# A change to a kernel

A Trainium2 kernel in raw Bass. Each change is traced through the code before it is run; then its result is given, and at the end why.

## The inputs

From the reference program:

~~~python
D_MODEL = 1024
BATCH = 1
SEQ = 256
DEPTH = 2
HEAD_DIM = 64
FOX_HEADS = 6
DIL_KV_HEADS = 4
DIL_PATTERNS = ((128, 1), (512, 4), (2048, 16))
DIL_Q_HEADS = DIL_KV_HEADS * len(DIL_PATTERNS)
MOBA_HEADS = 6
MOBA_BLOCK = 256
MOBA_TOPK = 3
Q_BLOCK = 128
ROPE_THETA = 500000.0
ROPE_DIM = HEAD_DIM // 4
N_BRANCH = 3
D_FF = -(-(8 * D_MODEL) // (3 * 256)) * 256
LN_EPS = 1e-5
DN_ALPHA = (2 * DEPTH) ** 0.25
DN_BETA = (8 * DEPTH) ** -0.25
IN_SIZES = (FOX_HEADS * HEAD_DIM, FOX_HEADS * HEAD_DIM, FOX_HEADS * HEAD_DIM, FOX_HEADS,
            DIL_Q_HEADS * HEAD_DIM, DIL_KV_HEADS * HEAD_DIM, DIL_KV_HEADS * HEAD_DIM,
            MOBA_HEADS * HEAD_DIM, MOBA_HEADS * HEAD_DIM, MOBA_HEADS * HEAD_DIM,
            N_BRANCH * D_MODEL)
D_IN = sum(IN_SIZES)
kernel_name = 'hybrid_fox_dilated_moba_deepnorm'
_drawn_inputs = setup_inputs
def setup_inputs(seed: int = 0) -> dict:
    key = jax.random.key(seed)
    ks = jax.random.split(key, 20)
    f32 = jnp.float32
    in_scales = (1.0, 1.0, DN_BETA, 0.1, 1.0, 1.0, DN_BETA, 1.0, 1.0, DN_BETA, 1.0)
    col_scale = jnp.concatenate([jnp.full((n,), sc, f32) for n, sc in zip(IN_SIZES, in_scales)])
    wa = FOX_HEADS * HEAD_DIM
    wb = DIL_KV_HEADS * HEAD_DIM
    wc = MOBA_HEADS * HEAD_DIM
    nrm = lambda k, shp: jax.random.normal(k, shp, f32)
    return {
        'x': nrm(ks[0], (BATCH, SEQ, D_MODEL)),
        'ln_in_g': 1.0 + 0.02 * nrm(ks[1], (D_MODEL,)),
        'ln_in_b': 0.02 * nrm(ks[2], (D_MODEL,)),
        'w_in': nrm(ks[3], (DEPTH, D_MODEL, D_IN)) * D_MODEL ** -0.5 * col_scale,
        'b_f': jax.random.uniform(ks[4], (DEPTH, FOX_HEADS), f32, 2.0, 6.0),
        'w_pa': nrm(ks[5], (DEPTH, wa, D_MODEL)) * wa ** -0.5,
        'w_pb': nrm(ks[6], (DEPTH, wb, D_MODEL)) * wb ** -0.5,
        'w_pc': nrm(ks[7], (DEPTH, wc, D_MODEL)) * wc ** -0.5,
        'w_o': nrm(ks[8], (DEPTH, D_MODEL, D_MODEL)) * D_MODEL ** -0.5 * DN_BETA,
        'ln1_g': 1.0 + 0.02 * nrm(ks[9], (DEPTH, D_MODEL)),
        'ln1_b': 0.02 * nrm(ks[10], (DEPTH, D_MODEL)),
        'w_gate': nrm(ks[11], (DEPTH, D_MODEL, D_FF)) * D_MODEL ** -0.5,
        'w_up': nrm(ks[12], (DEPTH, D_MODEL, D_FF)) * D_MODEL ** -0.5,
        'w_down': nrm(ks[13], (DEPTH, D_FF, D_MODEL)) * D_FF ** -0.5 * DN_BETA,
        'ln2_g': 1.0 + 0.02 * nrm(ks[14], (DEPTH, D_MODEL)),
        'ln2_b': 0.02 * nrm(ks[15], (DEPTH, D_MODEL)),
    }
def setup_inputs(seed=0):
    import zlib
    import numpy as np
    out = dict(_drawn_inputs(seed))
    spreads = {}
    factors = {'b_f': 32.824}
    for name, (base, spread) in spreads.items():
        noise = np.random.default_rng([zlib.crc32(name.encode()), seed]).standard_normal(out[name].shape)
        drawn = base * np.exp(spread * noise) if base else spread * noise
        out[name] = __import__('jax').numpy.asarray(drawn.astype(out[name].dtype))
    for name, factor in factors.items():
        out[name] = (out[name] * factor).astype(out[name].dtype)
    return out
~~~

## The kernel

This version passes the check below. Parts that the changes do not touch are left out, as marked.

~~~python
import math
from contextlib import ExitStack
import concourse.bass as bass
from concourse import mybir
F32 = mybir.dt.float32
F32R = mybir.dt.float32r
I32 = mybir.dt.int32
ALU = mybir.AluOpType
ACT = mybir.ActivationFunctionType
P = 128
D_MODEL, SEQ, DEPTH = 1024, 256, 2
HEAD_DIM, ROPE_HALF = 64, 8
# ... lines 13 to 15 left out
GROUPS = len(DIL_PATTERNS)
# ... lines 17 to 20 left out
TT = SEQ // P
KT = D_MODEL // P
NW = 512
# ... lines 24 to 27 left out
QKV = [
# ... lines 29 to 36 left out
]
BRANCH_KT = [3, 2, 3]
BRANCH_HEADS = [FOX_HEADS, DIL_KV_HEADS, MOBA_HEADS]
# ... lines 40 to 45 stand in the diff
def layer_pieces(layer, w):
    def rows(m, k0, nk, c0, width):
        return m[layer, k0 * P:(k0 + nk) * P, c0:c0 + width].rearrange("(k p) n -> p k n", p=P)
# ... lines 49 to 53 left out
    for c, (c0, width, _) in enumerate(QKV):
        for half in range(2):
            piece(("qkv", c, half), [(rows(w["w_in"], 4 * half, 4, c0, width), 0, width)], 4, width)
    for b, name in enumerate(("w_pa", "w_pb", "w_pc")):
        for n in range(2):
            for half in range(2):
                c0 = GATE0 + b * D_MODEL + n * NW
# ... lines 61 to 63 left out
    for half in range(2):
# ... lines 65 to 67 left out
        for half in range(2):
# ... lines 69 to 85 left out
    def next(self, key):
        self.n[key] = self.n.get(key, 0) + 1
        return self.n[key]
def write_plan(orders, base):
    plan = []
    count = Counts()
# ... lines 92 to 95 left out
    def aux_bank():
        aux[0] += 1
        return bank(6 + aux[0] % 2)
    def turn(src, buf, k0, nk, t, dst, dst_k0, ready):
        use = aux_bank()
        plan.append(("turn", src, buf, k0, nk, t, dst, dst_k0, use, ready, count.next("turn")))
        return use
# ... lines 103 to 116 left out
    def mm(i, t, lhs, outs, frees, lhs_ready, full=()):
        while lo_waiting and lo_waiting[0] <= i:
            split_lo()
        split_lo()
        if freed[0]:
            freed[0] -= 1
            split_hi()
        plan.append(("mm", i, t, lhs, outs, frees and not full, lhs_ready, full))
        if frees:
            release[i] = ("filled", full[-1]) if full else ("used", count.next("used"))
            freed[0] += 1
# ... lines 128 to 159 left out
    for _ in range(HI_SLOTS - 2):
        split_hi()
    staged = [0]
    events = []
    for layer, order in enumerate(orders):
        at = {name: base[layer] + n for n, name in enumerate(order)}
        g0 = 3 * layer
        units = [(b, p, t) for b in range(3) for p in range(PAIRS[b]) for t in range(TT)]
        stage_of = {}
        tick_at = [0]
        def tick():
            k = tick_at[0]
            tick_at[0] += 1
            if 0 <= k - 1 < len(units) and stage_of[k - 1]["b"] == 1:
# ... lines 174 to 180 stand in the diff
                b, p, t = units[k]
                u = layer * len(units) + k
# ... lines 183 to 219 stand in the diff
                f()
        def qkv_done(c, t, use):
            segs = []
            col = 0
            for kind, b, first, width in QKV[c][2]:
                segs.append((kind, b, first, col, width))
                col += width
            ev = None
# ... lines 228 to 236 stand in the diff
                ev["prev"] = events[-1 - STAGES] if len(events) > STAGES else None
                def turn_qk(ev=ev):
                    ev["bank"] = aux_bank()
# ... lines 240 to 248 stand in the diff
                        plan.append(("forget_sum", layer, aux_bank()))
                    attend(c > 3)
                    flush()
# ... lines 252 to 273 left out
        for c in range(2, len(QKV)):
            use = [bank(2 * (c % 2) + t) for t in range(TT)]
            for half in range(2):
# ... lines 277 to 290 stand in the diff
                        attend(True)
                        flush()
        def turn_merged(n, t):
            turned["m", n, t] = turn("merged", 0, 4 * n, 4, t, "act", 4 * n, ("merge", merged_done[n, t]))
        def proj(b):
            for n in range(2):
                for t in range(TT):
# ... lines 298 to 304 stand in the diff
                        merged_done[n, t] = count.next("merge")
                    attend(True)
            if b == 2:
# ... lines 308 to 311 left out
        wo_use = {}
        for t in range(TT):
            wo_use[t] = [bank(2 * n + t) for n in range(2)]
            for half in range(2):
# ... lines 316 to 322 stand in the diff
            if t:
                turn_x(0, 1)
            statistics({t: wo_use[t]}, 2)
            if t == 0:
                scale(t)
        hid = {}
        def gu_bank():
# ... lines 330 to 336 stand in the diff
                plan.append(("hidden", c, t, use, count.next("hid")))
        def turn_hid(c, t):
            turned["h", c, t] = turn("hid", c % 2, 0, 2, t, "y", 2 * (c % 3), ("bank", hid[c, t]))
        down_use = {t: None for t in range(TT)}
        def down(c, t, frees):
# ... lines 342 to 348 stand in the diff
            for c in range(2):
                use = gu_bank()
# ... lines 351 to 391 left out
    layer, second = (j - 1) // 2, (j - 1) % 2
    name = "ln2" if second else "ln1"
    return d[name + "_g"][layer], d[name + "_b"][layer]
def trunk(nc, d):
    orders, pieces, base = [], [], []
    for layer in range(DEPTH):
# ... lines 398 to 402 left out
    with ExitStack() as ctx:
        def sb(name, shape, dtype=F32):
            return ctx.enter_context(nc.sbuf_tensor(name, shape, dtype))
        def sem(name):
            return ctx.enter_context(nc.semaphore(name))
        bank = [ctx.enter_context(nc.psum_tensor(f"bank{b}", [P, 512], F32)) for b in range(8)]
# ... lines 409 to 411 left out
        x = [sb(f"x{t}", [P, D_MODEL]) for t in range(TT)]
        hi = {n: sb(n + "_hi", [P, k, SEQ], F32R) for n, k in
# ... lines 414 to 430 stand in the diff
        cum_row = sb("cum_row", [P, SEQ], F32R)
        pick = sb("pick", [P, FOX_HEADS], F32R)
        neg_max = sb("neg_max", [P, 8])
        denom = sb("denom", [P, 8])
        rdenom = sb("rdenom", [P, 8])
# ... lines 436 to 451 left out
        col = 0
# ... lines 453 to 456 left out
        ident = table(P)
# ... lines 458 to 463 left out
        filled = [sem(f"filled{b}") for b in range(8)]
        drained = [sem(f"drained{b}") for b in range(8)]
# ... lines 466 to 470 left out
        exp_done = sem("exp_done")
        summed = sem("summed")
        silu_done = sem("silu_done")
        merge_done = sem("merge_done")
        x_ready = sem("x_ready")
        x_loaded = [sem(f"x_loaded{t}") for t in range(TT)]
        gb_loaded = sem("gb_loaded")
        ident_loaded = sem("ident_loaded")
        tables_loaded = sem("tables_loaded")
        neg_abs_ready = sem("neg_abs_ready")
        log_ready = sem("log_ready")
        logf_ready = sem("logf_ready")
        logf_hi_done = sem("logf_hi_done")
# ... lines 484 to 489 stand in the diff
        pool_own = sem("pool_own")
        out_done = sem("out_done")
        raw_count, so_far = [], [0] * RAW_SLOTS
        for i, (transfers, _, _) in enumerate(pieces):
            so_far[i % RAW_SLOTS] += 16 * len(transfers)
            raw_count.append(so_far[i % RAW_SLOTS])
        def weights(ring, i, n_rows):
            _, nk, cols = pieces[i]
            return ring[i % n_rows][:, 0:nk * cols]
# ... lines 499 to 511 stand in the diff
            def load_gain_bias(j):
                g, b = norm_params(d, j)
                if j % 2:
                    b_pt, n_pt = last_probs
                    sp.wait_ge(filled[b_pt], n_pt)
# ... lines 517 to 561 left out
        def _(pool):
            own = 0
            def link(ins):
                nonlocal own
                own += 1
                ins.then_inc(pool_own, 1)
                pool.wait_ge(pool_own, own)
            for part in (logf_hi, logf_lo):
# ... lines 570 to 578 stand in the diff
                        "p (h d) -> p h d", d=HEAD_DIM)[:, :, 0:2 * ROPE_HALF].rearrange(
                        "p h (a i) -> p h a i", a=2)
# ... lines 581 to 587 stand in the diff
                    pool.tensor_tensor(v[:, :, 1, :], rc[:, :, 1, :], rs[:, :, 0, :], ALU.add).then_inc(roped, 1)
                    pool.wait_ge(roped, ev["rope_n"])
                elif step[0] == "sum":
                    u = step[1]
                    w, pr = u["w"], both_probs[u["t"]]
                    pool.wait_ge(exp_done, 2 * u["u"] + 2)
                    link(pool.tensor_tensor(pr[:, :, 0:w], pr[:, :, 0:w], pr[:, :, w:2 * w], ALU.add))
                    pool.tensor_tensor(pr[:, :, 0:w], pr[:, :, 0:w], pr[:, :, 2 * w:3 * w],
                                       ALU.add).then_inc(summed, 1)
        @block.scalar
        def _(act):
            own = 0
            def link(ins):
                nonlocal own
                own += 1
                ins.then_inc(act_own, 1)
                act.wait_ge(act_own, own)
            for step in PLAN:
                kind = step[0]
                if kind == "hi":
                    i = step[1]
                    act.wait_ge(raw_full[i % RAW_SLOTS], raw_count[i])
                    if i >= HI_SLOTS:
                        how, r = step[2]
                        if how == "filled":
                            act.wait_ge(filled[r[0]], r[1])
                        else:
                            act.wait_ge(piece_used, r)
                    act.copy(weights(w_hi, i, HI_SLOTS), weights(raw, i, RAW_SLOTS)).then_inc(hi_done, 1)
                elif kind == "turn":
                    _, src, buf, k0, nk, t, dst, dk, (b, n), _, idx = step
                    act.wait_ge(filled[b], n)
# ... lines 620 to 626 stand in the diff
                        if what == "qk":
                            if ev["prev"] is not None:
                                pb_, pn = ev["prev"]["bank"]
# ... lines 630 to 645 stand in the diff
                    act.wait_ge(filled[b], n)
                    act.copy(cum_row[:, :], bank[b][:, 0:SEQ]).then_inc(cum_hi_done, 1)
                elif kind == "forget":
                    _, layer, _ = step
                    act.wait_ge(neg_abs_ready, layer + 1)
# ... lines 651 to 661 left out
                elif kind == "scores" and not (step[1]["b"] == 1 and step[1]["t"]) or kind == "scores2":
                    u = step[1]
                    for e, (b, n) in enumerate(u["s2"] or u["s"]):
                        slot = 2 * (u["u"] % 4) + e
                        pr = prob[u["t"]][e][:, 0:(GROUPS if u["b"] == 1 else 1) * u["w"]]
                        act.wait_ge(drained[b], n)
                        act.activation(pr, pr, ACT.Exp, bias=neg_max[:, slot:slot + 1], scale=-1.0,
                                       accum_out=denom[:, slot:slot + 1]).then_inc(exp_done, 1)
                elif kind == "turn_p":
# ... lines 671 to 677 stand in the diff
                    if last_merge is not None:
                        act.wait_ge(merge_done, last_merge)
                    act.activation(act_fn[2 * nh + t][:, :], bank[b][:, :], ACT.Tanh, scale=0.5).then_inc(drained[b], 1)
                elif kind == "hidden":
                    _, c, t, (b, n), _ = step
                    act.wait_ge(filled[b], n)
# ... lines 684 to 686 left out
        def _(dve):
# ... lines 688 to 694 left out
            def link(ins):
                mark(ins)
                settle()
            for step in PLAN:
# ... lines 699 to 704 left out
                elif kind == "turn":
                    _, src, buf, k0, nk, t, dst, dk, (b, n), _, idx = step
                    dve.wait_ge(turn_hi, idx)
                    dve.tensor_tensor(lo[dst][:, dk:dk + nk, t * P:(t + 1) * P], group_view(bank[b], nk, P),
                                      hi[dst][:, dk:dk + nk, t * P:(t + 1) * P].bitcast(F32),
                                      ALU.subtract).then_inc(drained[b], 1)
                elif kind == "turn_qk":
                    ev = step[1]
# ... lines 713 to 725 stand in the diff
                    dve.scalar_tensor_tensor(out=f_neg_abs[:, :, :], in0=f_in[:, :, :], scalar=-1.0, in1=f_in[:, :, :],
                                             op0=ALU.mult, op1=ALU.min).then_inc(neg_abs_ready, 1)
                    dve.wait_ge(log_ready, layer + 1)
                    link(dve.scalar_tensor_tensor(out=neg_logf[:, :, :], in0=f_in[:, :, :], scalar=0.0,
                                                  in1=f_exp[:, :, :], op0=ALU.min, op1=ALU.subtract))
                    dve.tensor_scalar(neg_logf[:, :, :], neg_logf[:, :, :], -1.0 / SCALE, None,
                                      ALU.mult).then_inc(logf_ready, 1)
                    dve.wait_ge(logf_hi_done, layer + 1)
# ... lines 734 to 737 left out
                elif kind == "forget_sum":
                    _, layer, (b, n) = step
                    dve.wait_ge(cum_hi_done, layer + 1)
                    for r in (32, 96):
                        ins = dve.tensor_tensor(cum_row[r:r + 32, :], bank[b][r:r + 32, 0:SEQ],
                                                cum_row[r:r + 32, :].bitcast(F32), ALU.subtract)
                    ins.then_inc(drained[b], 1)
                elif kind == "scores":
                    u = step[1]
                    t, w, k0 = u["t"], u["w"], SEQ - u["w"]
                    for e, (b, n) in enumerate(u["s"]):
# ... lines 749 to 752 left out
                        if u["b"] == 1:
                            first = GROUPS if t == 0 else 2
# ... lines 755 to 760 left out
                elif kind == "scores2":
                    u = step[1]
                    w = u["w"]
                    for e, (b, n) in enumerate(u["s2"]):
                        slot = 2 * (u["u"] % 4) + e
                        pr = prob[u["t"]][e]
                        nm = neg_max[:, slot:slot + 1]
                        dve.wait_ge(drained[b], n - 1)
                        dve.wait_ge(filled[b], n)
# ... lines 770 to 785 stand in the diff
                    out = merged[t][:, nh * NW:(nh + 1) * NW]
                    sig = act_fn[2 * nh + t][:, :]
                    if br == 0:
                        dve.scalar_tensor_tensor(out=out, in0=sig, scalar=1.0, in1=bank[b][:, :],
                                                 op0=ALU.add, op1=ALU.mult).then_inc(drained[b], 1)
                    else:
                        dve.scalar_tensor_tensor(out=sig, in0=sig, scalar=1.0, in1=bank[b][:, :],
                                                 op0=ALU.add, op1=ALU.mult).then_inc(drained[b], 1)
# ... lines 794 to 851 left out
        def _(pe):
            def take(use):
                b, n = use
                if n > 1:
                    pe.wait_ge(drained[b], n - 1)
                return bank[b], filled[b]
            cum_use = {}
            pe.wait_ge(ident_loaded, 16)
# ... lines 860 to 866 stand in the diff
                    wh = weights(w_hi, i, HI_SLOTS).rearrange("p (k n) -> p k n", k=nk)
                    wl = weights(w_lo, i, HI_SLOTS).rearrange("p (k n) -> p k n", k=nk)
                    for use, _, _, start, _ in outs:
# ... lines 870 to 878 stand in the diff
                                                stop=stop and k == nk - 1 and p == 2)
                        if use in full:
                            ins.then_inc(filled[use[0]], 1)
                    if frees:
                        ins.then_inc(piece_used, 1)
                elif kind == "turn":
# ... lines 885 to 887 left out
                    else:
                        pe.wait_ge({"x": x_ready, "merge": merge_done}[what], r)
                    out, done = take(use)
                    for k in range(nk):
                        ins = pe.transpose(out[:, k * P:(k + 1) * P], source(src, buf, k0 + k, t), ident)
                    ins.then_inc(done, 1)
                elif kind == "turn_qk":
                    ev = step[1]
# ... lines 896 to 902 stand in the diff
                                           stage[ev["e"] % STAGES][:, k * P:(k + 1) * P], ident)
                    ins.then_inc(done, 1)
                elif kind == "forget_sum":
                    _, layer, use = step
                    cum_use[layer] = use
                    pe.wait_ge(logf_lo_done, layer + 1)
                    out, done = take(use)
                    for p, part in enumerate((logf_hi, logf_lo)):
                        pe.matmul(out[:, 0:SEQ], part[:, 0, :], upper_r[:, :], start=p == 0, stop=False)
                    for p, part in enumerate((logf_hi, logf_lo)):
# ... lines 913 to 925 stand in the diff
                    groups = [0]
                    if br == 1:
                        groups = [2] if kind == "scores2" else [0, 1] if t else [0, 1, 2]
                    for gi in groups:
                        off = 0 if kind == "scores2" else gi * w
                        q = pair + gi * PAIRS[1]
# ... lines 932 to 939 stand in the diff
                    if br == 0:
                        for e, (b, n) in enumerate(uses):
                            rows, h = slice(e * HEAD_DIM, (e + 1) * HEAD_DIM), 2 * pair + e
                            pe.matmul(bank[b][:, 0:w], pick[rows, h:h + 1].broadcast_to([HEAD_DIM, P]),
# ... lines 944 to 973 stand in the diff
    row = np.arange(P)[:, None]
    col = np.arange(SEQ)[None, :]
    f32 = np.float32
    ident = np.eye(P, dtype=f32)
# ... lines 978 to 987 left out
    return np.ascontiguousarray(np.concatenate(parts, axis=1).astype(f32))
_INS = ["x", "ln_in_g", "ln_in_b", "w_in", "b_f", "w_pa", "w_pb", "w_pc", "w_o", "ln1_g", "ln1_b",
        "w_gate", "w_up", "w_down", "ln2_g", "ln2_b"]
def kernel(**inputs):
# ... lines 992 to 998 stand in the diff
        if name == "x":
            a = a.reshape(SEQ, D_MODEL)
# ... lines 1001 to 1008 left out
~~~

## The check

Each version is built for the chip and then run in the instruction-level simulator with its race detector on. The run must end, and the outputs must be finite and agree with the reference within bounds. A version can fail by a data race, a semaphore race, a deadlock, NaN or inf, wrong values, a read of memory that it has not written, or a refusal by the build. The simulator fills memory that was never written with NaN and refuses most reads of bytes that still belong to an earlier tile. The race detector takes semaphore waits and drains, with what follows from them, as order. Queue order serves between TensorE's matmuls and transposes, except in the row-tile case below; on another engine it does not order a compute instruction's write after an earlier compute instruction's read, whatever the distance. It also counts as data races, when nothing orders them, two engines on one PSUM bank and 32-partition quadrant, reads included; two matmuls from different row tiles of one tiling mode into one bank and quadrant; and two Pool instructions in which different Q7 cores both read or both write the same 16 partitions, the cores being counted from each operand's start partition. A wait on an engine's compute instruction covers its earlier compute instructions. Most reads of SBUF or PSUM bytes last written under another tensor's name are refused, padding included.

## Change 1, to the kernel above

~~~diff
--- before.py
+++ after.py
@@ -40,6 +40,8 @@
 K_PAIR = [3, 6, 3]
 HI_SLOTS, RAW_SLOTS = 5, 3
 PAIRS = [h // 2 for h in BRANCH_HEADS]
+ACT_SLOTS = [[0, 1, 2, 3], [4, 5, 6, 7]]
+Y_SLOTS = [[0, 1, 2], [3, 4], [5, 0, 1]]
 HELD = 3
 STAGES = 2
 FFN_CHUNKS = D_FF // 256
@@ -174,7 +176,7 @@
                 plan.append(("sum", stage_of[k - 1]))
             if 0 <= k - 2 < len(units):
                 d = stage_of[k - 2]
-                d["pt"] = aux_bank()
+                d["pt"], d["pt_n"] = aux_bank(), count.next("pt")
                 d["last"] = k - 2 == len(units) - 1
                 plan.append(("turn_p", d))
             if k < len(units):
@@ -183,37 +185,31 @@
                 stage_of[k] = dict(b=b, p=p, t=t, s=[bank(4), bank(5)], u=u, w=(t + 1) * P,
                                    sum_n=count.next("sum") if b == 1 else 0, s2=None)
                 stage_of[k]["qk"] = qk_last[b]
-                plan.append(("scores", stage_of[k], g0 + b, layer))
+                plan.append(("scores", stage_of[k], layer))
         def half_tick():
             k = tick_at[0] - 1
             if 0 <= k < len(units) and stage_of[k]["b"] == 1 and stage_of[k]["t"]:
                 stage_of[k]["s2"] = [bank(4), bank(5)]
-                plan.append(("scores2", stage_of[k], g0 + 1))
-            if 0 <= k - 2 < len(units):
+                plan.append(("scores2", stage_of[k]))
+            if 0 <= k - 1 < len(units):
+                plan.append(("weigh", stage_of[k - 1]))
+            if 0 <= k - 2 < len(units) and stage_of[k - 2]["t"] == TT - 1:
                 d = stage_of[k - 2]
                 d["o"] = aux_bank()
-                plan.append(("values", d, g0 + d["b"]))
-                if d["p"] == PAIRS[d["b"]] - 1:
-                    last_y[d["b"], d["t"]] = d["o"]
-                    y_due.append((d["b"], d["t"]))
-        y_due = []
-        last_y = {}
+                plan.append(("values", d, count.next("values")))
+                for t in range(TT):
+                    y_turned[d["b"], t] = d["o"]
         qk_last = {}
         y_turned = {}
         later = []
         mid = [False]
         def attend(ticks):
-            due = y_due[:1]
-            del y_due[:1]
             if ticks and mid[0]:
                 half_tick()
                 mid[0] = False
             elif ticks and tick_at[0] < len(units) + 2:
                 tick()
                 mid[0] = True
-            for b, t in due:
-                y_turned[b, t] = turn("y", 0, 0, BRANCH_KT[b], t, "y", 3 * ((g0 + b) % 2),
-                                      ("bank", last_y[b, t]))
         def flush():
             todo, later[:] = list(later), []
             for f in todo:
@@ -228,9 +224,13 @@
             for kind, b, first, col, width in segs:
                 if kind == "qk":
                     staged[0] += 1
-                    ev = dict(e=staged[0], b=b, pair=first, np=width // P, t=t, rope=b > 0, g=g0 + b, col=col)
-            plan.append(("spread", layer, c, t, use, segs, ev, g0))
+                    ev = dict(e=staged[0], b=b, pair=first, np=width // P, t=t, rope=b > 0)
+            v_n = count.next("v") if any(seg[0] == "v" for seg in segs) else 0
+            plan.append(("spread", c, t, use, segs, ev, v_n))
+            if c == 2:
+                forget_from[0] = v_n
             if ev is not None:
+                ev["staged"] = ("v", v_n) if v_n else ("bank", use)
                 ev["rope_n"] = count.next("rope") if ev["rope"] else 0
                 ev["use"] = use
                 events.append(ev)
@@ -240,9 +240,10 @@
                     qk_last[ev["b"]] = ev["bank"]
                     plan.append(("turn_qk", ev))
                 later.append(turn_qk)
+        forget_from = [0]
         def qkv(c, t, halves, use, frees, tick_too):
             for half in halves:
-                mm(at[("qkv", c, half)], t, ("act", 4 * half), [(use, 0, QKV[c][1], half == 0, half == 1)],
+                mm(at[("qkv", c, half)], t, ("act", ACT_SLOTS[half]), [(use, 0, QKV[c][1], half == 0, half == 1)],
                    frees, turned[t, half], (use,) if half else ())
                 if tick_too and not (half == 1):
                     if c == 3 and t == TT - 1:
@@ -277,14 +278,14 @@
                 for t in range(TT):
                     qkv(c, t, (half,), use[t], t == TT - 1, c > 2)
             if c == 2:
-                plan.append(("forget", layer, use[TT - 1]))
+                plan.append(("forget", layer, forget_from[0]))
         merged_done = {}
         def gates(b):
             for n in range(2):
                 use = [bank(2 * n + t) for t in range(TT)]
                 for half in range(2):
                     for t in range(TT):
-                        mm(at[("gate", b, n, half)], t, ("act", 4 * half), [(use[t], 0, NW, half == 0, half == 1)],
+                        mm(at[("gate", b, n, half)], t, ("act", ACT_SLOTS[half]), [(use[t], 0, NW, half == 0, half == 1)],
                            t == TT - 1, turned[t, half], (use[t],) if half else ())
                         if half:
                             plan.append(("gate", n, t, use[t], merged_done.get((n, t)) if b == 2 else None))
@@ -298,7 +299,7 @@
                     use = bank(2 * n + t)
                     if (b, n, t) == (2, 1, 0):
                         turn_merged(0, 0)
-                    mm(at[("proj", b, n)], t, ("y", 3 * ((g0 + b) % 2)), [(use, 0, NW, True, True)],
+                    mm(at[("proj", b, n)], t, ("y", Y_SLOTS[b]), [(use, 0, NW, True, True)],
                        t == TT - 1, y_turned[b, t], (use,))
                     plan.append(("merge", b, n, t, use))
                     if b > 0:
@@ -316,7 +317,7 @@
                 for n in range(2):
                     if t == 1 and half == 1 and n == 1:
                         turn_x(0, 0)
-                    mm(at[("wo", half, n)], t, ("act", 4 * half), [(wo_use[t][n], 0, NW, half == 0, half == 1)],
+                    mm(at[("wo", half, n)], t, ("act", ACT_SLOTS[half]), [(wo_use[t][n], 0, NW, half == 0, half == 1)],
                        t == TT - 1, turned["m", half, t], (wo_use[t][n],) if half else ())
                     if half == 0 and t == 0:
                         turn_merged(1, n)
@@ -330,7 +331,7 @@
             gu_use[0] += 1
             return bank(4 + gu_use[0] % 2)
         def gate_up(c, t, half, use, frees):
-            mm(at[("gu", c, half)], t, ("act", 4 * half), [(use, 0, NW, half == 0, half == 1)],
+            mm(at[("gu", c, half)], t, ("act", ACT_SLOTS[half]), [(use, 0, NW, half == 0, half == 1)],
                frees, turned[t, half], (use,) if half else ())
             if half:
                 hid[c, t] = use
@@ -342,7 +343,7 @@
             if c == 0:
                 down_use[t] = [bank(2 * n + t) for n in range(2)]
             last = c == FFN_CHUNKS - 1
-            mm(at[("down", c)], t, ("y", 2 * (c % 3)),
+            mm(at[("down", c)], t, ("y", [2 * (c % 3), 2 * (c % 3) + 1]),
                [(down_use[t][n], n * NW, NW, c == 0, last) for n in range(2)],
                frees, turned["h", c, t], tuple(down_use[t]) if last else ())
         for t in range(TT):
@@ -414,17 +415,17 @@
               (("act", KT), ("y", 6))}
         lo = {n: sb(n + "_lo", [P, k, SEQ], F32R) for n, k in
               (("act", KT), ("y", 6))}
-        values = [sb(f"values{s}", [P, TT, 384]) for s in range(2)]
-        qk_hi = [sb(f"qk_hi{s}", [P, 8, SEQ], F32R) for s in range(2)]
-        qk_lo = [sb(f"qk_lo{s}", [P, 8, SEQ], F32R) for s in range(2)]
+        shapes = [("ac", 384, 6), ("b", 256, 8)]
+        v_hi, v_lo = ([sb(f"v_{part}_{n}", [P, TT, width], F32R) for n, width, _ in shapes] for part in ("hi", "lo"))
+        qk_hi, qk_lo = ([sb(f"qk_{part}_{n}", [P, pairs, SEQ], F32R) for n, _, pairs in shapes]
+                        for part in ("hi", "lo"))
         stage = [sb(f"stage{s}", [P, 512]) for s in range(STAGES)]
         shared = sb("shared", [P, 2 * GROUPS * (P + SEQ)])
         both_probs = [shared[:, 0:2 * GROUPS * P].rearrange("p (e k) -> p e k", e=2),
                       shared[:, 2 * GROUPS * P:].rearrange("p (e k) -> p e k", e=2)]
         prob = [[both_probs[t][:, e, :] for e in range(2)] for t in range(TT)]
         gain_bias = shared[:, 0:2 * D_MODEL].rearrange("p (a n) -> p a n", a=2)
-        prob_t = sb("prob_t", [P, 2 * SEQ])
-        y = sb("y", [P, TT, 384])
+        prob_t_hi, prob_t_lo = (sb(f"prob_t_{part}", [P, 3, 2 * P], F32R) for part in ("hi", "lo"))
         act_fn = [sb(f"act_fn{s}", [P, 512]) for s in range(4)]
         merged = [sb(f"merged{t}", [P, D_MODEL]) for t in range(TT)]
         tables = sb("tables", [P, TABLE_COLS])
@@ -484,6 +485,10 @@
         logf_lo_done = sem("logf_lo_done")
         logf_zeroed = sem("logf_zeroed")
         qk_hi_done = sem("qk_hi_done")
+        v_hi_done = sem("v_hi_done")
+        prob_t_hi_done = sem("prob_t_hi_done")
+        weighed = sem("weighed")
+        y_hi_done = sem("y_hi_done")
         cum_hi_done = sem("cum_hi_done")
         act_own = sem("act_own")
         dve_own = sem("dve_own")
@@ -499,13 +504,21 @@
         def source(src, buf, k, t):
             if src == "x":
                 return x[t][:, k * P:(k + 1) * P]
-            if src == "y":
-                return y[:, t, k * P:(k + 1) * P]
             if src == "merged":
                 return merged[t][:, k * P:(k + 1) * P]
             return act_fn[2 * buf + t][:, 256 + k * P:256 + (k + 1) * P]
         def group_view(ap, groups, width):
             return ap[:, 0:groups * width].rearrange("p (g k) -> p g k", g=groups)
+        def own_blocks(o):
+            return [(slice(e * HEAD_DIM, (e + 1) * HEAD_DIM),
+                     o[e * HEAD_DIM:(e + 1) * HEAD_DIM, :].rearrange("p (t e q) -> p t e q", t=TT, e=2)[:, :, e, :])
+                    for e in range(2)]
+        def wait_staged(engine, ev):
+            what, r = ev["staged"]
+            if what == "v":
+                engine.wait_ge(v_hi_done, r)
+            else:
+                engine.wait_ge(drained[r[0]], r[1])
         block = ctx.enter_context(nc.Block())
         @block.sync
         def _(sp):
@@ -570,9 +583,8 @@
                 pool.memset(part[:, :, :].bitcast(F32), 0.0).then_inc(logf_zeroed, 1)
             pool.wait_ge(tables_loaded, 48)
             for step in PLAN:
-                if step[0] == "spread" and step[6] is not None and step[6]["rope"]:
-                    ev = step[6]
-                    b, n = ev["use"]
+                if step[0] == "spread" and step[5] is not None and step[5]["rope"]:
+                    ev = step[5]
                     heads = 2 * ev["np"]
                     t = ev["t"]
                     v = stage[ev["e"] % STAGES][:, 0:heads * HEAD_DIM].rearrange(
@@ -581,7 +593,7 @@
                     c4 = cos[:, t, :].unsqueeze(1).unsqueeze(1).broadcast_to([P, heads, 2, ROPE_HALF])
                     s4 = sin[:, t, :].unsqueeze(1).unsqueeze(1).broadcast_to([P, heads, 2, ROPE_HALF])
                     rc, rs = rope_cos[:, 0:heads], rope_sin[:, 0:heads]
-                    pool.wait_ge(drained[b], n)
+                    wait_staged(pool, ev)
                     link(pool.tensor_tensor(rc, v, c4, ALU.mult))
                     link(pool.tensor_tensor(rs, v, s4, ALU.mult))
                     link(pool.tensor_tensor(v[:, :, 0, :], rc[:, :, 0, :], rs[:, :, 1, :], ALU.subtract))
@@ -620,7 +632,7 @@
                     act.copy(hi[dst][:, dk:dk + nk, t * P:(t + 1) * P],
                              group_view(bank[b], nk, P)).then_inc(turn_hi, 1)
                 elif kind == "spread":
-                    _, layer, c, t, (b, n), segs, ev, g0 = step
+                    _, c, t, (b, n), segs, ev, v_n = step
                     act.wait_ge(filled[b], n)
                     for s, (what, br, first, col0, width) in enumerate(segs):
                         src = bank[b][:, col0:col0 + width]
@@ -630,16 +642,16 @@
                                 act.wait_ge(filled[pb_], pn)
                             out = stage[ev["e"] % STAGES][:, 0:width]
                         elif what == "v":
-                            out = values[(g0 + br) % 2][:, t, first:first + width]
+                            out = v_hi[br % 2][:, t, first:first + width]
                         else:
                             out = f_in[:, t, :]
                         ins = act.copy(out, src)
-                    ins.then_inc(drained[b], 1)
+                    ins.then_inc(v_hi_done if v_n else drained[b], 1)
                 elif kind == "turn_qk":
                     ev = step[1]
                     b, n = ev["bank"]
                     act.wait_ge(filled[b], n)
-                    act.copy(qk_hi[ev["g"] % 2][:, ev["pair"]:ev["pair"] + ev["np"], ev["t"] * P:(ev["t"] + 1) * P],
+                    act.copy(qk_hi[ev["b"] % 2][:, ev["pair"]:ev["pair"] + ev["np"], ev["t"] * P:(ev["t"] + 1) * P],
                              group_view(bank[b], ev["np"], P)).then_inc(qk_hi_done, 1)
                 elif kind == "forget_sum":
                     _, layer, (b, n) = step
@@ -671,7 +683,17 @@
                     u = step[1]
                     b, n = u["pt"]
                     act.wait_ge(filled[b], n)
-                    act.copy(prob_t[:, 0:2 * u["w"]], bank[b][:, 0:2 * u["w"]]).then_inc(drained[b], 1)
+                    t = u["t"]
+                    act.copy(prob_t_hi[:, t:2 * t + 1, :], group_view(bank[b], t + 1, 2 * P)
+                             ).then_inc(prob_t_hi_done, 1)
+                elif kind == "values":
+                    _, u, _ = step
+                    b, n = u["o"]
+                    act.wait_ge(filled[b], n)
+                    for rows, own_block in own_blocks(bank[b]):
+                        ins = act.copy(hi["y"][rows, Y_SLOTS[u["b"]][u["p"]], :].rearrange("p (t q) -> p t q", t=TT),
+                                       own_block)
+                    ins.then_inc(y_hi_done, 1)
                 elif kind == "gate":
                     _, nh, t, (b, n), last_merge = step
                     act.wait_ge(filled[b], n)
@@ -713,13 +735,21 @@
                     b, n = ev["bank"]
                     pairs, cols = slice(ev["pair"], ev["pair"] + ev["np"]), slice(ev["t"] * P, (ev["t"] + 1) * P)
                     dve.wait_ge(qk_hi_done, ev["e"])
-                    dve.tensor_tensor(qk_lo[ev["g"] % 2][:, pairs, cols], group_view(bank[b], ev["np"], P),
-                                      qk_hi[ev["g"] % 2][:, pairs, cols].bitcast(F32),
+                    dve.tensor_tensor(qk_lo[ev["b"] % 2][:, pairs, cols], group_view(bank[b], ev["np"], P),
+                                      qk_hi[ev["b"] % 2][:, pairs, cols].bitcast(F32),
                                       ALU.subtract).then_inc(drained[b], 1)
+                elif kind == "spread" and step[6]:
+                    _, c, t, (b, n), segs, ev, v_n = step
+                    dve.wait_ge(v_hi_done, v_n)
+                    for what, br, first, col0, width in segs:
+                        if what == "v":
+                            dve.tensor_tensor(v_lo[br % 2][:, t, first:first + width], bank[b][:, col0:col0 + width],
+                                              v_hi[br % 2][:, t, first:first + width].bitcast(F32),
+                                              ALU.subtract).then_inc(drained[b], 1)
                 elif kind == "forget":
-                    _, layer, (fb, fn) = step
+                    _, layer, v_n = step
                     dve.wait_ge(tables_loaded, 48)
-                    dve.wait_ge(drained[fb], fn)
+                    dve.wait_ge(v_hi_done, v_n)
                     link(dve.tensor_tensor(f_in[:, :, :], f_in[:, :, :],
                                            f_bias[:, layer, :].unsqueeze(1).broadcast_to([P, TT, FOX_HEADS]),
                                            ALU.add))
@@ -770,16 +800,35 @@
                         dve.tensor_tensor_reduce(group_view(pr, GROUPS, w)[:, 2, :], bank[b][:, 0:w],
                                                  dil_mask[:, 2, :], -SCALE, nm, ALU.add, ALU.min,
                                                  nm).then_inc(drained[b], 1)
+                elif kind == "weigh":
+                    u = step[1]
+                    s0 = 2 * (u["u"] % 4)
+                    if u["b"] == 1:
+                        dve.wait_ge(summed, u["sum_n"])
+                    else:
+                        dve.wait_ge(exp_done, 2 * u["u"] + 2)
+                    link(dve.reciprocal(rdenom[:, s0:s0 + 2], denom[:, s0:s0 + 2]))
+                    for e in range(2):
+                        pr = prob[u["t"]][e][:, 0:u["w"]]
+                        ins = dve.tensor_scalar(pr, pr, rdenom[:, s0 + e:s0 + e + 1], None, ALU.mult)
+                    ins.then_inc(weighed, 1)
+                elif kind == "turn_p":
+                    u = step[1]
+                    b, n = u["pt"]
+                    t = u["t"]
+                    dve.wait_ge(prob_t_hi_done, u["pt_n"])
+                    dve.tensor_tensor(prob_t_lo[:, t:2 * t + 1, :], group_view(bank[b], t + 1, 2 * P),
+                                      prob_t_hi[:, t:2 * t + 1, :].bitcast(F32),
+                                      ALU.subtract).then_inc(drained[b], 1)
                 elif kind == "values":
-                    u = step[1]
+                    _, u, y_n = step
                     b, n = u["o"]
-                    s0, h0 = 2 * (u["u"] % 4), 2 * u["p"] * HEAD_DIM
-                    dve.wait_ge(filled[b], n)
-                    link(dve.reciprocal(rdenom[:, s0:s0 + 2], denom[:, s0:s0 + 2]))
-                    dve.tensor_tensor(y[:, u["t"], h0:h0 + 2 * HEAD_DIM].rearrange("p (e c) -> p e c", e=2),
-                                      group_view(bank[b], 2, HEAD_DIM),
-                                      rdenom[:, s0:s0 + 2].unsqueeze(2).broadcast_to([P, 2, HEAD_DIM]),
-                                      ALU.mult).then_inc(drained[b], 1)
+                    k = Y_SLOTS[u["b"]][u["p"]]
+                    dve.wait_ge(y_hi_done, y_n)
+                    for rows, own_block in own_blocks(bank[b]):
+                        by_t = [m["y"][rows, k, :].rearrange("p (t q) -> p t q", t=TT) for m in (lo, hi)]
+                        ins = dve.tensor_tensor(by_t[0], own_block, by_t[1].bitcast(F32), ALU.subtract)
+                    ins.then_inc(drained[b], 1)
                 elif kind == "merge":
                     _, br, nh, t, (b, n) = step
                     dve.wait_ge(filled[b], n)
@@ -860,7 +909,7 @@
             for step in PLAN:
                 kind = step[0]
                 if kind == "mm":
-                    _, i, t, (lhs, k0), outs, frees, (lb, ln), full = step
+                    _, i, t, (lhs, slots), outs, frees, (lb, ln), full = step
                     _, nk, cols = pieces[i]
                     pe.wait_ge(drained[lb], ln)
                     pe.wait_ge(lo_done, i + 1)
@@ -870,9 +919,9 @@
                         if start:
                             take(use)
                     for o, (use, c0, width, start, stop) in enumerate(outs):
-                        for k in range(nk):
-                            xh = hi[lhs][:, k0 + k, t * P:(t + 1) * P]
-                            xl = lo[lhs][:, k0 + k, t * P:(t + 1) * P]
+                        for k, at_k in enumerate(slots):
+                            xh = hi[lhs][:, at_k, t * P:(t + 1) * P]
+                            xl = lo[lhs][:, at_k, t * P:(t + 1) * P]
                             for p, (a, w) in enumerate(((xh, wh), (xh, wl), (xl, wh))):
                                 ins = pe.matmul(bank[use[0]][:, 0:width], a, w[:, k, c0:c0 + width],
                                                 start=start and k == 0 and p == 0,
@@ -896,7 +945,7 @@
                     if ev["rope"]:
                         pe.wait_ge(roped, ev["rope_n"])
                     else:
-                        pe.wait_ge(drained[ev["use"][0]], ev["use"][1])
+                        wait_staged(pe, ev)
                     out, done = take(ev["bank"])
                     for k in range(ev["np"]):
                         ins = pe.transpose(out[:, k * P:(k + 1) * P],
@@ -913,13 +962,13 @@
                         ins = pe.matmul(out[:, P:SEQ], part[:, 1, :], upper_r[:, 0:P], start=False, stop=p == 1)
                     ins.then_inc(done, 1)
                 elif kind in ("scores", "scores2"):
-                    u, g = step[1], step[2]
+                    u = step[1]
                     br, pair, t, w = u["b"], u["p"], u["t"], u["w"]
                     qb, qn = u["qk"]
                     pe.wait_ge(drained[qb], qn)
                     uses = u["s"] if kind == "scores" else u["s2"]
                     if br == 0:
-                        cb, cn = cum_use[step[3]]
+                        cb, cn = cum_use[step[2]]
                         pe.wait_ge(drained[cb], cn)
                     for use in uses:
                         take(use)
@@ -932,8 +981,8 @@
                         for p, (a, k) in enumerate(((qk_hi, qk_hi), (qk_hi, qk_lo), (qk_lo, qk_hi))):
                             for e, (b, n) in enumerate(uses):
                                 rows = slice(e * HEAD_DIM, (e + 1) * HEAD_DIM)
-                                ins = pe.matmul(bank[b][:, off:off + w], a[g % 2][rows, q, t * P:(t + 1) * P],
-                                                k[g % 2][rows, K_PAIR[br] + pair, 0:w], start=p == 0,
+                                ins = pe.matmul(bank[b][:, off:off + w], a[br % 2][rows, q, t * P:(t + 1) * P],
+                                                k[br % 2][rows, K_PAIR[br] + pair, 0:w], start=p == 0,
                                                 stop=p == 2 and br > 0)
                                 if br and p == 2 and gi == groups[-1]:
                                     ins.then_inc(filled[b], 1)
@@ -944,30 +993,25 @@
                                       cum_row[rows, 0:w], start=False, stop=True).then_inc(filled[b], 1)
                 elif kind == "turn_p":
                     u = step[1]
-                    if u["b"] == 1:
-                        pe.wait_ge(summed, u["sum_n"])
-                    else:
-                        pe.wait_ge(exp_done, 2 * u["u"] + 2)
+                    pe.wait_ge(weighed, u["u"] + 1)
                     out, done = take(u["pt"])
-                    w = u["w"]
-                    for e in range(2):
-                        for j in range(u["t"] + 1):
-                            ins = pe.transpose(out[:, e * w + j * P:e * w + (j + 1) * P],
-                                               prob[u["t"]][e][:, j * P:(j + 1) * P], ident)
+                    for j in range(u["t"] + 1):
+                        for e in range(2):
+                            c0 = (2 * j + e) * P
+                            ins = pe.transpose(out[:, c0:c0 + P], prob[u["t"]][e][:, j * P:(j + 1) * P], ident)
                     ins.then_inc(done, 1)
                 elif kind == "values":
-                    _, u, g = step
+                    _, u, _ = step
                     pb_, pn = u["pt"]
                     pe.wait_ge(drained[pb_], pn)
                     out, done = take(u["o"])
-                    w = u["w"]
-                    for e in range(2):
-                        h = 2 * u["p"] + e
-                        for j in range(u["t"] + 1):
-                            ins = pe.matmul(out[:, e * HEAD_DIM:(e + 1) * HEAD_DIM],
-                                            prob_t[:, e * w + j * P:e * w + (j + 1) * P],
-                                            values[g % 2][:, j, h * HEAD_DIM:(h + 1) * HEAD_DIM],
-                                            start=j == 0, stop=j == u["t"])
+                    pair = slice(u["p"] * P, (u["p"] + 1) * P)
+                    for j in range(TT):
+                        cols = slice(j * 2 * P, 4 * P)
+                        for p, (v, pt) in enumerate(((v_hi, prob_t_hi), (v_hi, prob_t_lo), (v_lo, prob_t_hi))):
+                            moving = pt[:, 2 * j:2 + j, :].rearrange("p a q -> p (a q)")
+                            ins = pe.matmul(out[:, cols], v[u["b"] % 2][:, j, pair], moving,
+                                            start=j == 0 and p == 0, stop=j == TT - 1 and p == 2)
                     ins.then_inc(done, 1)
 def constant_tables():
     import numpy as np
@@ -992,7 +1036,7 @@
     import numpy as np
     import concourse.bacc as bacc
     from concourse.bass_utils import run_bass_kernel_spmd
-    nc = bacc.Bacc("TRN2", target_bir_lowering=False, num_devices=1, dynamic_dma_scratch_size=1024)
+    nc = bacc.Bacc("TRN2", target_bir_lowering=False, num_devices=1, dynamic_dma_scratch_size=512)
     arrays, d = {}, {}
     for name in _INS:
         a = np.ascontiguousarray(inputs[name])
~~~

### Trace

1. Hunks in order.
 - Constants `ACT_SLOTS` and `Y_SLOTS` replace slot arithmetic.
 - Plan: `pt_n` count; `weigh` per unit at the half tick; `values` only for t = 1, covering both t; the y turns are removed; `y_turned` names the `o` bank.
 - Spread: V chunks carry `v_n`, and `ev["staged"]` picks the wait. `forget` carries a V count.
 - mm takes slot lists.
 - Buffers: `v_hi/v_lo` ("ac" 384, "b" 256), `qk` (6 and 8 pairs), `prob_t_hi/lo` [P,3,256]; `values`, `y`, `prob_t` go.
 - Four new semaphores: `v_hi_done`, `prob_t_hi_done`, `weighed`, `y_hi_done`.
 - Pool waits through `wait_staged`. ACT writes `v_hi`, `prob_t_hi` and `hi["y"]`; DVE writes the lo halves and scales the probabilities.
 - PE: transposes ordered by j then e; values matmuls now give y transposed.
 - Scratch size 1024 to 512.

2. Tuple indices. `("spread", c, t, use, segs, ev, v_n)` puts ev at 5 and v_n at 6. Pool uses `step[5]`, DVE tests `step[6]`, ACT unpacks seven names. `("scores", stage, layer)` has layer at 2, read by `cum_use[step[2]]` only when br == 0, and `scores2` is only branch 1. These agree.

3. Values arithmetic. Unit t = 0 fills group 0 (`t:2*t+1` = 0:1) and t = 1 fills groups 1:3. Inside a group, `c0 = (2*j+e)*P` gives (e, q). For j = 0, moving is groups 0:2, 512 columns into 0:512; these are (t0,j0) and (t1,j0). For j = 1, moving is group 2:3, 256 columns into 256:512, which is (t1,j1). Key block 1 reaches only query block 1, as causality needs. The stationary operand is 128 keys by 128 (head e, d), so rows e*64.. hold head e. `own_blocks` reads "(t e q)" at the same e and drops the cross blocks. The result lies at slot p, columns t*128+q, which is the layout proj reads.

4. PSUM bits. The first matmul (j = 0, p = 0) starts over the whole 0:512, and later ones accumulate, the j = 1 ones on columns already written. The Trainium skill's PSUM page says the start flag clears the bank's bits and flagless matmuls add where set, so the sum is right. Columns 0:256 get no stop of their own; that page says the last flag has no effect on the chip, and `forget_sum` leaves 0:128 the same way. 512 fp32 fits one bank.

5. Is each bank use drained exactly once? turn_p: DVE once. values: DVE once, on the second row block. A spread with V: ACT now increments `v_hi_done` and DVE increments `drained` inside the loop, once per V segment. Two V segments in one chunk would count twice. The QKV rows are left out; V widths are 384, 256 and 384, and a chunk is at most 512 columns, so two whole V segments cannot share one. DVE reads the bank only after ACT's last copy, so no two engines meet there.

6. Who orders the staged Q/K in a V chunk? `v_hi_done` sits on ACT's last copy and covers the stage copy. Pool and PE wait for it through `wait_staged`. `forget` uses the v_n of c = 2, last t, so both `f_in` blocks are written.

7. Does `weigh` synchronise? Half tick k emits weigh(k-1). For branch 1, sum(k-1) stands at tick k, earlier, and `summed` follows Pool's `exp_done` wait. The exp of a t = 1 dilated unit comes from `scores2` at half k-1, also earlier. The reciprocal is linked, so the pointer scalar is fresh, as the Vector page's stale-read warning requires. `rdenom` slots repeat at u+4; the reciprocal link of u-3 has already settled the reads of u-4. PE waits `weighed >= u+1`; units 0, 7 and 31 need 1, 8 and 32, and every unit increments once. After half 16 emits weigh(15), k = 17 emits none.

8. Reuse of prob. DVE's scores(k) write prob of k-2's parity after `filled` of the scores matmuls, and PE issued turn_p(k-2) before them. The gain load waits for the last turn_p, which itself waited `weighed`. Closed.

9. Reuse of `prob_t`. Values of a pair stand at half k, the next turn_p at tick k+1. ACT overwrites group 0 only after that turn's `filled`, behind the values matmuls in TensorE order. The lo half follows `prob_t_hi_done >= pt_n`, which ACT raises once per turn_p. PE's wait on the t = 1 `drained` covers the t = 0 DVE write before it.

10. Reuse of V. Branch 2 overwrites `v_hi[0]`, as it overwrote the same parity before. Fox's last values, unit 5, stay at half tick 7, the time the old code read that buffer for t = 1. t = 0 values move later, by one tick, no later than that. The attend after half 1 is left out, but the old unit-5 read put the same demand on V of pair 2. For pairs 0 and 1 values come at ticks 3 and 5. Layer 1's fox V now reuses the buffer of layer 0's moba, which was read before proj(2) and the whole FFN.

11. Reuse of Y slots, the sharpest new question: moba pair 1 writes slot 0, which proj(0) reads. Unit 13 has values at half tick 15, attend number 31 counting from 0. The printed mm calls allow at most one attend per matmul group: c = 3 gives at most 2 (half 0 passes False), and c = 4 to 7 gives 16 if the 3590 columns make eight chunks. That is 18; gates(0) adds 8 and proj(0) 4, making 30. So attend 31 comes after all proj(0) matmuls, assuming gates(0), proj(0), gates(1) in order; that call order is left out. ACT waits `filled[o]`, behind proj(0) in TensorE order. Pair 0 may come at attend 27, during proj(0), and takes slot 5, which proj(0) does not read. Pair 2 takes slot 1 at attend 35. Dilated writes 3 and 4, free of both neighbours.

12. Does proj see all of y? `y_turned` is the last pair's `o`. DVE drained earlier pairs' banks before it, and each DVE step waited `y_hi_done`. Dilated's last values are at half 11, moba's at half 17 (attend 35), before proj(2).

13. Deadlock. Every new wait is met by an entry at or before it in the plan, and in one step the order is PE, ACT, DVE, so no cycle closes.

14. Operands. The new DVE subtracts have one PSUM input and matching start partitions 0 or 64. The new matmul operands are F32R tensors written as F32R by ACT or DVE. Pool touches no PSUM.

15. Space. Out: 6144 + 32768 + 2048 + 3072 = 44032 bytes. In: 10240 + 28672 + 6144 = 45056. Growth is 1024 bytes, with a 512-byte cut in the scratch argument. The weight rings and tables are left out, so the total cannot be formed. No Pool DMA is printed that needs the scratch.

16. Weighing. Arithmetic, counts and reuse all close on printed lines. The riskiest new access is ACT's write of `hi["y"]` slot 0 for moba pair 1, closed by `act.wait_ge(filled[b], n)` behind proj(0). What remains open is that hidden call order and the tight SBUF total. The forecast is that the version passes.

Verdict before the run: it passes the check (chance of passing: 80 in 100).

### Result

The version passed the check.

## Why change 1 passed

A near version failed with a data race:

~~~text
RaceCondition: Single-core race (core 0)
WRITE(y_hi) without proper synchronization with prior op READ(y_hi) which is PE instruction #776, but this WRITE is only synchronized with PE instructions through #774.
Prior Instruction I-4161 :  PE Matmult out=[dt.float32@bank2_set:[[512, 128], [1, 512]]] in=[dt.float32r@w_lo1_set:[[2048, 128], [1, 512]], dt.float32r@y_hi_set:[[1536, 128], [1, 128]]] start_tensor_calc=False stop_tensor_calc=False tile_size=(128, 128) tile_position=(0, 0) 
Current Instruction I-855 : ACT TensorCopy wait:S[filled7]>=18 out=[dt.float32r@y_hi_set:[[1536, 64], [1, 256]]] in=[dt.float32@bank7_set:[[512, 64], [256, 2], [1, 128]]] 
~~~

From that version to this one (the hunks that bear on the fault; 12 others are left out):

~~~diff
--- before.py
+++ after.py
@@ -41,4 +41,6 @@
 HI_SLOTS, RAW_SLOTS = 5, 3
 PAIRS = [h // 2 for h in BRANCH_HEADS]
+ACT_SLOTS = [[0, 1, 2, 3], [4, 5, 6, 7]]
+Y_SLOTS = [[0, 1, 2], [3, 4], [5, 0, 1]]
 HELD = 3
 STAGES = 2
@@ -298,5 +300,5 @@
                     if (b, n, t) == (2, 1, 0):
                         turn_merged(0, 0)
-                    mm(at[("proj", b, n)], t, ("y", 3 * ((g0 + b) % 2)), [(use, 0, NW, True, True)],
+                    mm(at[("proj", b, n)], t, ("y", Y_SLOTS[b]), [(use, 0, NW, True, True)],
                        t == TT - 1, y_turned[b, t], (use,))
                     plan.append(("merge", b, n, t, use))
@@ -686,9 +688,9 @@
                              ).then_inc(prob_t_hi_done, 1)
                 elif kind == "values":
-                    _, u, g, _ = step
+                    _, u, _ = step
                     b, n = u["o"]
                     act.wait_ge(filled[b], n)
                     for rows, own_block in own_blocks(bank[b]):
-                        ins = act.copy(hi["y"][rows, 3 * (g % 2) + u["p"], :].rearrange("p (t q) -> p t q", t=TT),
+                        ins = act.copy(hi["y"][rows, Y_SLOTS[u["b"]][u["p"]], :].rearrange("p (t q) -> p t q", t=TT),
                                        own_block)
                     ins.then_inc(y_hi_done, 1)
@@ -820,7 +822,7 @@
                                       ALU.subtract).then_inc(drained[b], 1)
                 elif kind == "values":
-                    _, u, g, y_n = step
+                    _, u, y_n = step
                     b, n = u["o"]
-                    k = 3 * (g % 2) + u["p"]
+                    k = Y_SLOTS[u["b"]][u["p"]]
                     dve.wait_ge(y_hi_done, y_n)
                     for rows, own_block in own_blocks(bank[b]):
@@ -918,7 +920,7 @@
                             take(use)
                     for o, (use, c0, width, start, stop) in enumerate(outs):
-                        for k in range(nk):
-                            xh = hi[lhs][:, k0 + k, t * P:(t + 1) * P]
-                            xl = lo[lhs][:, k0 + k, t * P:(t + 1) * P]
+                        for k, at_k in enumerate(slots):
+                            xh = hi[lhs][:, at_k, t * P:(t + 1) * P]
+                            xl = lo[lhs][:, at_k, t * P:(t + 1) * P]
                             for p, (a, w) in enumerate(((xh, wh), (xh, wl), (xl, wh))):
                                 ins = pe.matmul(bank[use[0]][:, 0:width], a, w[:, k, c0:c0 + width],
~~~

The tightest place is the reuse of `hi["y"]` and `lo["y"]` by moba while fox's projection still reads them. With attends counted from 0, moba pair 0 (unit 11) has its values at half tick 13, attend 27. On the trace's count, which rests partly on left-out lines, the four groups of `proj(0)` carry attends 26 to 29, so the two groups with n = 1 come after those values in the plan.

The near version wrote slot `3 * (g % 2) + u["p"]`. In layer 0 that is slot 0 for moba pair 0, which fox's projection reads from `3 * ((g0 + b) % 2)`. The message fits: the read outputs to bank2, which `bank(2 * n + t)` gives for n = 1, t = 0. ACT's write waits only for `filled7`, which stands for earlier PE work. The message prints no slot, so pair 0 and slot 0 are likely.

`Y_SLOTS = [[0, 1, 2], [3, 4], [5, 0, 1]]` sends pair 0 to slot 5, which neither fox nor dilated uses. Pairs 1 and 2 take slots 0 and 1 at attends 31 and 35, after all of `proj(0)`. There `act.wait_ge(filled[b], n)` follows those reads, since the TensorE page has matmuls complete in program order. The deciding rule, from the message and the check, is that a write by one engine needs a wait covering every read by another engine of the data it replaces, including reads that stand later in the plan.

On a chip. No chip run of this version is shown, and a pass in the simulator leaves that open.

The trace in hindsight. The forecast was right. Step 11 decided it: it placed pair 0 "at attend 27, during proj(0)" and gave it slot 5, with pair 1's slot 0 at attend 31. The near version's bank2 read fits that count. Step 16 names pair 1 as the riskiest write, while the near version's failure likely falls on pair 0, whose protection is the move to slot 5; step 11 had already stated it. The eight chunks, the order of gates and projections and the last attends of `qkv` rested on left-out lines. The pass settles for the checker the ordering doubt and the unsummed SBUF total of step 15.

To carry over. When a producer's steps are interleaved with a consumer's matmuls and their buffer is shared by slot number, count where each single write falls among the consumer's reads. A write placed before the consumer's last group needs a slot that group does not read if its wait covers only earlier matmuls.
